# A change to a kernel

A Trainium2 kernel in raw Bass. Each change is traced through the code before it is run; then its result is given, and at the end why.

## The inputs

From the reference program:

~~~python
D_MODEL = 1024
BATCH = 1
SEQ = 1024
DEPTH = 2
GRID_W = 64
CTX_LEN = 256
CONV_DIM = 1024
CONV_WIDTH = 3
MLSTM_HEADS = 4
MLSTM_HEAD_DIM = 256
MLSTM_DIM = MLSTM_HEADS * MLSTM_HEAD_DIM
MLSTM_CHUNK = 64
MLSTM_K_SCALE = MLSTM_HEAD_DIM ** -0.5
NEG_INIT = -1e30
MLA_HEADS = 16
QK_NOPE_DIM = 128
QK_ROPE_DIM = 64
V_HEAD_DIM = 128
Q_LORA_RANK = 384
KV_LORA_RANK = 256
MLA_DIM = MLA_HEADS * V_HEAD_DIM
MLA_SCALE = (QK_NOPE_DIM + QK_ROPE_DIM) ** -0.5
ROPE_BASE = 10000.0
Q_BLOCK = 128
EVEN_IN_SIZES = (CONV_DIM, CONV_DIM, CONV_DIM, CONV_DIM, MLSTM_DIM, MLSTM_DIM, MLSTM_DIM, MLSTM_DIM, MLSTM_DIM, 4 * MLSTM_HEADS)
EVEN_IN_DIM = 4 * CONV_DIM + 5 * MLSTM_DIM + 4 * MLSTM_HEADS
EVEN_MIX_DIM = CONV_DIM + MLSTM_DIM
ODD_IN_SIZES = (Q_LORA_RANK, KV_LORA_RANK, QK_ROPE_DIM, MLA_DIM)
ODD_IN_DIM = Q_LORA_RANK + KV_LORA_RANK + QK_ROPE_DIM + MLA_DIM
N_EVEN = (DEPTH + 1) // 2
N_ODD = DEPTH // 2
LN_EPS = 1e-5
RMS_EPS = 1e-6
_drawn_inputs = setup_inputs
def setup_inputs(seed: int = 0) -> dict:
    key = jax.random.key(seed)
    ks = jax.random.split(key, 20)
    def nrm(k, shape, s):
        return jax.random.normal(k, shape, jnp.float32) * s
    i_bias = nrm(ks[10], (N_EVEN, 2, 1, MLSTM_HEADS), 0.1)
    f_bias = jnp.linspace(3.0, 6.0, MLSTM_HEADS, dtype=jnp.float32) + nrm(ks[11], (N_EVEN, 2, 1, MLSTM_HEADS), 0.1)
    return {
        'x': nrm(ks[0], (BATCH, SEQ, D_MODEL), 1.0),
        'c': nrm(ks[1], (BATCH, D_MODEL), 1.0),
        'ctx': nrm(ks[2], (BATCH, CTX_LEN, D_MODEL), 1.0),
        'c_ctx': nrm(ks[3], (D_MODEL,), 1.0),
        'mod_w': nrm(ks[4], (DEPTH, D_MODEL, 3 * D_MODEL), 0.5 * D_MODEL ** -0.5),
        'mod_b': nrm(ks[5], (DEPTH, 3 * D_MODEL), 0.01),
        'ln_g': 1.0 + nrm(ks[6], (DEPTH, D_MODEL), 0.01),
        'ln_b': nrm(ks[7], (DEPTH, D_MODEL), 0.01),
        'ev_w_in': nrm(ks[8], (N_EVEN, D_MODEL, EVEN_IN_DIM), D_MODEL ** -0.5),
        'ev_conv_w': nrm(ks[9], (N_EVEN, CONV_WIDTH, CONV_DIM), CONV_WIDTH ** -0.5),
        'ev_gate_b': jnp.concatenate([i_bias, f_bias], axis=2).reshape(N_EVEN, 4 * MLSTM_HEADS),
        'ev_w_out': nrm(ks[12], (N_EVEN, EVEN_MIX_DIM, D_MODEL), DEEPNORM_BETA * EVEN_MIX_DIM ** -0.5),
        'od_w_in': nrm(ks[13], (N_ODD, D_MODEL, ODD_IN_DIM), D_MODEL ** -0.5),
        'od_q_norm': 1.0 + nrm(ks[14], (N_ODD, Q_LORA_RANK), 0.01),
        'od_w_uq': nrm(ks[15], (N_ODD, Q_LORA_RANK, MLA_HEADS * (QK_NOPE_DIM + QK_ROPE_DIM)), Q_LORA_RANK ** -0.5),
        'od_kv_norm': 1.0 + nrm(ks[16], (N_ODD, KV_LORA_RANK), 0.01),
        'od_w_ukv': nrm(ks[17], (N_ODD, KV_LORA_RANK, MLA_HEADS * (QK_NOPE_DIM + V_HEAD_DIM)), KV_LORA_RANK ** -0.5),
        'od_w_out': nrm(ks[18], (N_ODD, MLA_DIM, D_MODEL), DEEPNORM_BETA * MLA_DIM ** -0.5),
    }
def setup_inputs(seed=0):
    import zlib
    import numpy as np
    out = dict(_drawn_inputs(seed))
    spreads = {}
    factors = {'ln_g': 4.055,
     'ln_b': 4.193,
     'od_w_in': 2.99,
     'od_q_norm': 8.0,
     'od_w_uq': 8.0,
     'od_kv_norm': 8.0,
     'od_w_ukv': 2.959,
     'od_w_out': 3.004}
    for name, (base, spread) in spreads.items():
        noise = np.random.default_rng([zlib.crc32(name.encode()), seed]).standard_normal(out[name].shape)
        drawn = base * np.exp(spread * noise) if base else spread * noise
        out[name] = __import__('jax').numpy.asarray(drawn.astype(out[name].dtype))
    for name, factor in factors.items():
        out[name] = (out[name] * factor).astype(out[name].dtype)
    return out
~~~

## The kernel

This version passes the check below. Parts that the changes do not touch are left out, as marked.

~~~python
import concourse.bass as bass
from concourse import mybir
from contextlib import ExitStack
import numpy as np
D = 1024
CTX, LAT = 256, 1024
T = CTX + LAT
P = 128
KD = D // P
NT = T // P
NC = CTX // P
HEADS, HD = 4, 256
MIX = 2048
KM = MIX // P
AH, DN, DR = 16, 128, 64
QR, KVR = 384, 256
CHUNKS = [(0, 256), (256, 512), (768, 512)]
NEG = -1e30
# ... lines 19 to 21 left out
K_SCALE = float(HD ** -0.5)
# ... lines 23 to 26 left out
def f(ap):
    return ap.bitcast(F32)
def mm3(nc, out, w, x, first=True, last=True):
    (whi, wlo), (xhi, xlo) = w, x
    nc.tensor.matmul(out, whi, xhi, start=first, stop=False)
    nc.tensor.matmul(out, whi, xlo, start=False, stop=False)
    return nc.tensor.matmul(out, wlo, xhi, start=False, stop=last)
class Space:
# ... lines 35 to 42 left out
    def sb(self, name, shape, dt=F32):
        return self.ctx.enter_context(self.nc.sbuf_tensor(f"{self.tag}_{name}", shape, dt))
    def bank(self, name, banks=1):
        return self.ctx.enter_context(self.nc.psum_tensor(f"{self.tag}_{name}", [P, 512 * banks], F32))
    def sem(self, name):
        self.sems.append(self.nc.alloc_semaphore(name=f"{self.tag}_{name}"))
        return self.sems[-1]
# ... lines 50 to 94 stand in the diff
            return slice(t0, t0 + n)
        def scale(k, j):
            v = 1 if j == 0 else 0
            return mod_col[:, 0, KD + k, v:v + 1], mod_col[:, 0, k, v:v + 1]
        def split_cols(tile, d, g):
# ... lines 100 to 204 stand in the diff
            def columns(k):
                dve.wait_ge(cols_done, k + 1)
                both = b_col[:, 0, :].rearrange("p (h k) -> p h k", h=2)[:, :, k].unsqueeze(2).broadcast_to([P, 2, 2])
                dst = mod_col[:, 0, :, :].rearrange("p (h k) v -> p h k v", h=2)[:, :, k, :]
# ... lines 209 to 217 stand in the diff
                dve.wait_ge(u_hi_ok, piece_at[(k, j)])
                nc.vector.tensor_tensor(u_lo[:, k, span(j)], u_raw[:, k, span(j)], f(u_hi[:, k, span(j)]), ALU.subtract).then_inc(u_lo_d, 1)
            nc.vector.memset(ones[:, :], 1.0).then_inc(ones_ok, 1)
# ... lines 221 to 227 left out
            nc.vector.tensor_tensor(cs[:, :, 2:4], c_silu[:, :, :], f(cs[:, :, 0:2]), ALU.subtract).then_inc(cs_ok, 1)
            w_low(0)
# ... lines 230 to 261 stand in the diff
                if k:
                    pe.wait_ge(col_ok, k)
                for half in range(2):
# ... lines 265 to 290 stand in the diff
            pe.wait_ge(cs_ok, 1)
# ... lines 292 to 311 stand in the diff
        COLS += [D + P * j, 2 * D + P * j, P * j, 3 * D + P * j]
        KIND += ["conv_c", "conv_x", "conv_b", "conv_z"]
# ... lines 314 to 337 left out
    vt_at = numbered((h, j, g) for h in heads for j in range(2) for g in range(3))
    tap_at = numbered((h, j) for h in heads for j in range(2))
# ... lines 340 to 346 stand in the diff
    MOD_SUMS = {(0, 1): 0, (0, 2): 1, (1, 0): 2, (1, 1): 3, (1, 2): 4, (2, 0): 5, (2, 1): 6, (2, 2): 7}
    row_at = numbered((h, v) for h in (0, 3) for v in range(MODS[h][2]))
    with ExitStack() as ctx:
        s = Space(nc, ctx, "v")
        w_raw = keep["w_raw"]
# ... lines 352 to 354 left out
        k_hi = s.sb("kk_hi", [P, 2, T], F32R)
        k_lo_at = next_offset(nc)
        k_lo = s.sb("kk_lo", [P, 2, T], F32R)
# ... lines 358 to 361 left out
        row = {"i": keep["gate_i"], "f": keep["gate_f"]}
        for m, x in enumerate(("e", "b", "m", "keep")):
            row[x] = over(nc, f"v_row_{x}", [R36, T], F32, v_at + 4 * T * m)
# ... lines 365 to 382 stand in the diff
        X, Y = x_bank[:, 0:HD + 2], y_bank[:, 0:HD + 2]
        z_half = [z_bank[:, 512 * j:512 * j + 512] for j in range(2)]
        Z = z_bank[:, :].rearrange("p (j c) -> p j c", c=512)[:, :, 0:HD + 2]
        prep_bank = lambda c: e_bank[:, :] if c % 2 == 0 else z_half[1]
        v_bank = [x_bank[:, :], y_bank[:, :], z_half[0]]
# ... lines 388 to 393 stand in the diff
        vt, vt_hi, vt_ok = s.sem("vt"), s.sem("vt_hi"), s.sem("vt_ok")
        tap1_ok, tap2_ok, tap3_ok = s.sem("tap1_ok"), s.sem("tap2_ok"), s.sem("tap3_ok")
# ... lines 396 to 402 left out
        ht, ht_used = s.sem("ht"), s.sem("ht_used")
        mod_in = [s.sem(f"mod_in{x}") for x in range(3)]
        mod_acc, mod_sum, mod_kept, bias_in, g_out = (s.sem(n) for n in ("mod_acc", "mod_sum", "mod_kept", "bias_in", "g_out"))
        w_src = a["ev_w_in"].rearrange("a (k p) n -> p (a k) n", p=P)
        mix_rows = a["mixT"].rearrange("(j p) t -> j p t", p=P)
        block = ctx.enter_context(nc.Block())
# ... lines 409 to 414 stand in the diff
                return span(buf[0], j)
# ... lines 416 to 423 left out
        def _(sp):
            def load_w(h, t):
# ... lines 426 to 428 left out
                col = COLS[t] + HD * h
# ... lines 430 to 435 left out
            def store(h, which, row, ready):
                sem, count = ready
# ... lines 438 to 440 left out
            def load_mod(h, k):
                layer, col, _ = MODS[h]
                if k >= 3:
                    sp.wait_ge(mod_acc, last_mod(h, k - 3))
                elif h:
                    sp.wait_ge(ht_used, ht_at[(h - 1, 1, 2)])
                sp.dma_start(mw[k % 3][:, :], a["mod_w"][layer, k * P:(k + 1) * P, col:col + D]).then_inc(mod_in[k % 3], 16)
            def load_bias(h):
                layer, col, _ = MODS[h]
                sp.wait_ge(mod_acc, last_mod(h, 5))
                sp.dma_start(mw[2][0:1, :], a["mod_b"][layer:layer + 1, col:col + D]).then_inc(bias_in, 16)
            def store_rows(h):
                layer, _, variants = MODS[h]
# ... lines 454 to 460 stand in the diff
                    load_w(*tiles[tile_no[(h, t)] + 1])
# ... lines 462 to 513 left out
        def _(act):
            def split(h, t):
# ... lines 516 to 519 left out
                nc.scalar.copy(w[n % 2][0][:, :, :], w_raw[:, :, :]).then_inc(w_hi_ok, 1)
            def evacuate(h, t, j):
# ... lines 522 to 525 left out
                src = pj[j][:, 0:n]
# ... lines 527 to 533 stand in the diff
                    else:
                        act.wait_ge(ones_ok, 1)
                    nc.scalar.copy(span(buf[t - 4], j), src).then_inc(pj_free_a, 1)
# ... lines 537 to 579 left out
            def scores_hi(h, n, d):
                act.wait_ge(sw_f_ok, step_at[(h, n, d)])
                nc.scalar.copy(sw[d][0][:, :], wgt[d][n % 2][:, :]).then_inc(sw_hi_ok, 1)
            def after_state(h, n, d):
                c, st = chunk(n, d), (h, n, d)
                col = 4 * d + h
                if n:
                    act.wait_ge(y_done, with_inter[st])
                    nc.scalar.mul(num[d][:, :], Y, gate_col[:, 1, c, col:col + 1]).then_inc(inter_ok, 1)
# ... lines 589 to 596 stand in the diff
                    act.wait_ge(f_log, 2)
                    nc.scalar.activation(row["e"][:, :], row["e"][:, :], ACT.Ln, bias=1.0).then_inc(f_log, 1)
                if (t, j) == (2, 1):
                    act.wait_ge(g_step, 8)
                    nc.scalar.activation(row["f"][:, :], row["f"][:, :], ACT.Exp).then_inc(g_exp, 1)
                    nc.scalar.activation(row["b"][:, :], row["b"][:, :], ACT.Exp).then_inc(g_exp, 1)
# ... lines 603 to 611 stand in the diff
                if tile_no[(h, t)] + 1 < len(tiles):
# ... lines 613 to 632 left out
        def _(dve):
# ... lines 634 to 676 left out
                    nc.vector.tensor_copy(by_chunk("keep"), spread(dec_c)).then_inc(g_step, 1)
# ... lines 678 to 694 left out
            def evacuate(h, t, j):
# ... lines 696 to 714 left out
                else:
# ... lines 716 to 719 left out
                    else:
                        which = (t - 14) // 2
                        dve.wait_ge(pj_free_a, act_free[(h, t - 1, j)])
                        last = nc.vector.scalar_tensor_tensor(span(buf[which], j), span(buf[which], j), 1.0, tan(t, j), ALU.add, ALU.mult)
# ... lines 724 to 796 left out
            def modulation(h):
                layer, col, variants = MODS[h]
                dve.wait_ge(mod_sum, h + 1)
                if col == 2 * D:
                    dve.wait_ge(bias_in, 16 if h == 0 else 32)
                    for v in range(variants):
                        for o in range(2):
                            cols = slice(512 * o, 512 * o + 512)
                            last = nc.vector.tensor_tensor(mw[v][0:1, cols], h_bank[2 * v + o][0:1, :], mw[2][0:1, cols], ALU.add)
                else:
                    half = slice(col // P, col // P + KD)
                    sums = x_bank[:, 0:4 * KD].rearrange("p (v k e) -> p k v e", v=2, e=2)[:, :, :, 0]
                    last = nc.vector.tensor_tensor(mod_col[:, layer, half, :], sums, b_col[:, layer, half].unsqueeze(2).broadcast_to([P, KD, 2]), ALU.add)
                last.then_inc(mod_kept, 1)
            dve.wait_ge(cw_in, 16)
            for h, t in tiles:
# ... lines 813 to 820 left out
                for j in range(3):
                    evacuate(h, t, j)
                    if h == 0:
# ... lines 824 to 830 stand in the diff
                    if n is not None and j == 0:
# ... lines 832 to 850 left out
        def _(pe):
# ... lines 852 to 864 left out
            def v_transposes(h, j):
# ... lines 866 to 870 left out
                for g, (c0, nch) in enumerate(VGROUPS):
                    if j:
                        pe.wait_ge(vt_ok, vt_at[(h, 0, g)])
                    for c in range(nch):
                        col = (c0 + c) * P + (1 if c0 + c < NC else 3)
                        last = nc.tensor.transpose(v_bank[g][:, c * P:(c + 1) * P], buf[j][:, col:col + P], ident[:, :])
                    last.then_inc(vt, 1)
            def prepare(h, c):
                t0, bank = c * P, prep_bank(c)
# ... lines 880 to 882 left out
                elif h:
                    pe.wait_ge(ht_used, ht_at[(h - 1, 1, 2)])
                else:
                    pe.wait_ge(const_ok, 1)
                    pe.wait_ge(g_kept, 10)
# ... lines 888 to 895 stand in the diff
                c, g = chunk(n, d), step_at[st]
                t0, prev = c * P, before(h, n, d)
                if n == 0 and d == 0:
                    pe.wait_ge(ones_ok, 1)
                    pe.wait_ge(vt_ok, vt_at[(h, 1, 2)])
                    pe.wait_ge(prep_ok, prep_at[(h, NT - 1)])
# ... lines 902 to 927 left out
            def modulation_sums(h):
                layer, col, variants = MODS[h]
# ... lines 930 to 935 stand in the diff
                            last = nc.tensor.matmul(h_bank[2 * v + o][0:2, :], ones[:, 0:2], acc[:, v, 512 * o:512 * o + 512], start=True, stop=True)
                else:
                    for v in range(2):
                        for c in range(KD):
                            at = 2 * (KD * v + c)
                            last = nc.tensor.matmul(x_bank[:, at:at + 2], acc[:, v, c * P:(c + 1) * P], ones[:, 0:2], start=True, stop=True)
# ... lines 942 to 957 stand in the diff
                        v_transposes(h, t - 5)
                    if n is not None and j:
                        state(h, n, j - 1)
                if t == NTILE - 1:
                    pe.wait_ge(h_ok, step_at[(h, NT - 1, 1)])
                    for j in range(2):
                        for g, (c0, nch) in enumerate(VGROUPS):
                            if (j, g) == (1, 2):
                                pe.wait_ge(ht_used, ht_at[(h, 0, 0)])
                            bank = h_bank[3 * j + g]
# ... lines 968 to 970 left out
def stage_out(nc, a, keep, layer):
    H = KM // 2
    ident, mod_col = keep["ident"], keep["mod_col"]
    count = NT if layer == 0 else LAT // P
    variant = lambda n: 1 if layer == 0 and n < NC else 0
    src = (a["mixT"] if layer == 0 else a["ogT"]).rearrange("(k p) t -> p k t", p=P)
# ... lines 977 to 979 left out
    w_src = a["ev_w_out" if layer == 0 else "od_w_out"].rearrange("a (k p) n -> k p (a n)", p=P)
    first_row = NC if layer == 0 else 0
    half_at = numbered((n, h) for n in range(count) for h in range(2))
    YB = 3
    with ExitStack() as ctx:
        s = Space(nc, ctx, f"o{layer}")
        w_hi = s.sb("w_hi", [P, KM, D], F32R)
        w_at = next_offset(nc)
        w_lo = s.sb("w_lo", [P, KM, D], F32R)
        w_raw = over(nc, f"o{layer}_w_raw", [P, KM, D], F32, w_at)
# ... lines 990 to 1004 left out
        y_bank = [s.bank(f"y_bank{i}", 2) for i in range(YB)]
        t_bank = [s.bank(f"t_bank{g}") for g in range(2)]
        w_in = [s.sem(f"w_in{k}") for k in range(KM)]
# ... lines 1008 to 1010 left out
        w_hi_ok, w_ok, m_hi_ok, m_ok = s.sem("w_hi_ok"), s.sem("w_ok"), s.sem("m_hi_ok"), s.sem("m_ok")
# ... lines 1012 to 1017 left out
        cols = lambda o: slice(512 * o, 512 * o + 512)
        half = lambda h: slice(H * h, H * h + H)
# ... lines 1020 to 1237 left out
    SLOTS, RING = 3, 5
# ... lines 1239 to 1260 left out
        u_hi = s.sb("u_hi", [P, KD, T], F32R)
        u_at = next_offset(nc)
        u_lo = s.sb("u_lo", [P, KD, T], F32R)
        u_raw = over(nc, "l_u_raw", [P, KD, T], F32, u_at)
        w_hi, w_lo, w_raw = [], [], []
# ... lines 1266 to 1274 left out
        ones, eps = s.sb("ones", [P, P]), s.sb("eps", [P, 1])
        q_gain, kv_gain = s.sb("q_gain", [P, 3]), s.sb("kv_gain", [P, 2])
        pj = [s.bank(f"pj{i}") for i in range(RING)]
        ss = [s.bank(f"ss{i}") for i in range(3)]
        u_in = {x: s.sem(f"u_in{x[0]}{x[1]}") for x in pieces}
        w_in = [s.sem(f"w_in{b}") for b in range(SLOTS)]
        gain_in, rope_in, set_ok = s.sem("gain_in"), s.sem("rope_in"), s.sem("set_ok")
        u_hi_ok, u_ok, w_hi_ok, w_ok, pj_done, sq_ok, ss_done = (s.sem(n) for n in (
            "u_hi_ok", "u_ok", "w_hi_ok", "w_ok", "pj_done", "sq_ok", "ss_done"))
# ... lines 1284 to 1288 left out
        w_src = a["od_w_in"].rearrange("a (k p) n -> p (a k) n", p=P)
# ... lines 1290 to 1292 left out
        bank = lambda op: pj[done_at[op] % RING]
        block = ctx.enter_context(nc.Block())
        def span(j):
            t0, n = CHUNKS[j]
            return slice(t0, t0 + n)
# ... lines 1298 to 1506 left out
def stage_attend(nc, a, keep):
    lq, lkv, kr2, rope, ident = keep["lq"], keep["lkv"], keep["kr2"], keep["rope"], keep["ident"]
# ... lines 1509 to 1512 left out
    RING = 5
# ... lines 1514 to 1537 left out
    at = {op: n + 1 for n, op in enumerate(
        PROLOGUE + [op for h, t in slots for op in values(h, t) + turned_ops(moved(h, t)) + projections(h, t)] + TAIL)}
    with_hi = {op: n + 1 for n, op in enumerate(op for op in at if op[0] in ("T", "kn", "qn", "v"))}
    with ExitStack() as ctx:
        s = Space(nc, ctx, "t")
        qn = [s.pair(f"qn{b}", [P, LAT]) for b in range(2)]
# ... lines 1544 to 1549 stand in the diff
        pt_hi = s.sb("pt_hi", [P, NT, 512], F32R)
# ... lines 1551 to 1555 left out
        bias, total, rec = ([s.sb(f"{n}{x}", [P, 1]) for x in range(2)] for n in ("bias", "total", "rec"))
        S = s.bank("scores", 3)
        ring = [s.bank(f"ring{x}") for x in range(RING)]
        raw_in, w_hi_ok, w_ok = s.sem("raw_in"), s.sem("w_hi_ok"), s.sem("w_ok")
# ... lines 1560 to 1568 left out
        bank = lambda op: ring[at[op] % RING]
# ... lines 1570 to 1656 left out
            def high(op):
                if op[0] not in ("T", "kn", "qn", "v"):
                    return
                act.wait_ge(ring_done, at[op])
                dst, src = place(op, 0)
                if op[0] == "qn":
                    nc.scalar.mul(dst, src, ATT_SCALE).then_inc(ring_hi, 1)
                else:
                    nc.scalar.copy(dst, src).then_inc(ring_hi, 1)
# ... lines 1666 to 1716 left out
            def low(op):
                kind, ps = op[0], bank(op)
                if kind == "qr":
                    p, j = op[1:]
                    HR = DR // 2
                    cols = slice(512 * j, 512 * j + 512)
                    dve.wait_ge(ring_done, at[op])
                    if (p, j) != (0, 0):
                        dve.wait_ge(turn_ok, 2 * p + j)
                    if p and j == 0:
                        dve.wait_ge(qs_ok, 2 * p)
                    nc.vector.tensor_tensor(turn[:, cols], ps[:, :], rope[:, 0, cols], ALU.mult)
                    for r in (0, DR):
                        nc.vector.tensor_tensor(part[r + HR:r + DR, :], ps[r:r + HR, :], rope[r:r + HR, 1, cols], ALU.mult)
                        last = nc.vector.tensor_tensor(part[r:r + HR, :], ps[r + HR:r + DR, :], rope[r + HR:r + DR, 1, cols], ALU.mult)
                    last.then_inc(ring_free, 1)
                elif kind == "PV":
                    h, x = op[1:]
                    dve.wait_ge(ring_done, at[op])
                    dve.wait_ge(zg_in[x], 16 * (h + 1))
                    nc.vector.scalar_tensor_tensor(zg[x][:, :], ps[:, :], 0.5, zg[x][:, :], ALU.mult, ALU.mult).then_inc(ring_free, 1)
                else:
                    dve.wait_ge(ring_hi, with_hi[op])
                    dst, src = place(op, 1)
                    hi = f(place(op, 0)[0])
                    if kind == "qn":
                        nc.vector.scalar_tensor_tensor(dst, src, ATT_SCALE, hi, ALU.mult, ALU.subtract).then_inc(ring_free, 1)
                    else:
                        nc.vector.tensor_tensor(dst, src, hi, ALU.subtract).then_inc(ring_free, 1)
# ... lines 1746 to 1867 left out
def numbered(events):
    return {e: n + 1 for n, e in enumerate(events)}
def over(nc, name, shape, dt, offset):
    return nc.alloc_sbuf_tensor_at(name, shape, dt, offset=offset)
def next_offset(nc):
    return (nc.sbuf_base + 31) // 32 * 32
def constants():
    s, t = np.meshgrid(np.arange(P), np.arange(P), indexing="ij")
    mask = np.stack([np.where(s <= t, 0, NEG), np.where(s >= t, 0, NEG)]).astype(np.float32)
# ... lines 1877 to 1893 left out
def build(nc, a):
    with ExitStack() as ctx:
        s = Space(nc, ctx, "k")
        keep = {
            "ident": s.sb("ident", [P, P]),
            "mod_col": s.sb("mod_col", [P, 2, 2 * KD, 2]),
            "c_silu": s.sb("c_silu", [P, KD, 2]),
            "b_col": s.sb("b_col", [P, 2, 2 * KD]),
            "ones": s.sb("ones", [P, 80]),
# ... lines 1903 to 1905 left out
        with ExitStack() as even:
            se = Space(nc, even, "e")
# ... lines 1908 to 1919 stand in the diff
            stage_even(nc, a, keep)
        stage_out(nc, a, keep, 0)
        with ExitStack() as odd:
# ... lines 1923 to 1938 left out
~~~

## The check

Each version is built for the chip and then run in the instruction-level simulator with its race detector on. The run must end, and the outputs must be finite and agree with the reference within bounds. A version can fail by a data race, a semaphore race, a deadlock, NaN or inf, wrong values, a read of memory that it has not written, or a refusal by the build. The simulator fills memory that was never written with NaN and refuses most reads of bytes that still belong to an earlier tile.

## Change 1, to the kernel above

~~~diff
--- before.py
+++ after.py
@@ -50,45 +50,45 @@
     def pair(self, name, shape):
         return self.sb(name + "_hi", shape, F32R), self.sb(name + "_lo", shape, F32R)
 def stage_modulate(nc, a, keep):
-    SLOTS, R36 = 4, 36
+    SPANS = ((0, 2), (2, 4), (4, 8))
     u_hi, u_lo, mod_col, ident = keep["u_hi"], keep["u_lo"], keep["mod_col"], keep["ident"]
-    gate_i, gate_f = keep["gate_i"], keep["gate_f"]
+    g_pre = keep["g_pre"]
     c_silu, b_col, ones = keep["c_silu"], keep["b_col"], keep["ones"]
     w_first, (wv_hi, wv_lo) = keep["w_raw"], keep["w0"]
     G0 = 4 * D + 5 * D
-    PIECES = [(k, j) for k in range(KD) for j in (2, 0, 1)]
+    ORDER = (1, 2, 0)
+    PIECES = [(k, j) for k in range(KD) for j in ORDER]
     piece_at = numbered(PIECES)
-    by_dve = numbered(x for x in PIECES if x[1] < 2)
+    by_dve = numbered((k, j) for k in range(KD) for j in (0, 1))
     with ExitStack() as ctx:
         s = Space(nc, ctx, "m")
         u_raw = over(nc, "m_u_raw", [P, KD, T], F32, keep["u_lo_at"])
-        x_tok = [s.sb(f"x_tok{n}", [P, D]) for n in range(NT)]
+        x_tok = s.sb("x_tok", [P, NT, D])
         w_hi = [s.sb(f"w_hi{b}", [P, KD, 2 * P], F32R) for b in range(2)]
         w_lo, w_raw = [], []
-        for b in range(SLOTS):
+        for b in range(2):
             at = next_offset(nc)
-            w_lo.append(s.sb(f"w_lo{b}", [P, KD, 2 * P], F32R))
-            w_raw.append(over(nc, f"m_w_raw{b}", [P, KD, 2, P], F32, at))
+            w_lo.append(s.sb(f"w_lo{b}", [P, KD, 2, 2 * P], F32R))
+            w_raw.append(over(nc, f"m_w_raw{b}", [P, KD, 2, 2 * P], F32, at))
         c_row, c_tanh = s.sb("c_row", [2 * KD, P]), s.sb("c_tanh", [2 * KD, P])
         cs = s.sb("cs", [P, KD, 4], F32R)
         sel = s.sb("sel", [4, 2])
         rows = s.sb("rows", [4, 2 * P])
         gw_raw = s.sb("gw_raw", [P, KD, 16])
         gw_hi, gw_lo = s.pair("gw", [P, KD, P])
-        g_pre = s.sb("g_pre", [P, 1])
         tp_bank = [s.bank(f"tp{j}") for j in range(3)]
         gate_bank = [s.bank(f"gate{j}") for j in range(3)]
         r_bank, col_bank = s.bank("r"), s.bank("col")
-        x_in = [[s.sem(f"x_in{h}{j}") for j in range(3)] for h in range(2)]
-        w_in = [s.sem(f"w_in{b}") for b in range(SLOTS)]
+        x_in = [[s.sem(f"x_in{q}{j}") for j in range(3)] for q in range(3)]
+        w_in = [s.sem(f"w_in{q}") for q in range(5)]
         c_in, ident_in, sel_in, b_in, gw_in, pre_in, first_in = (s.sem(n) for n in ("c_in", "ident_in", "sel_in", "b_in", "gw_in", "pre_in", "first_in"))
         c_t, c_s, c_tp, c_ok, cs_hi, cs_ok, b_ok, ones_ok = (s.sem(n) for n in ("c_t", "c_s", "c_tp", "c_ok", "cs_hi", "cs_ok", "b_ok", "ones_ok"))
         w_hi_ok, w_lo_ok, r_done, rows_ok = (s.sem(n) for n in ("w_hi_ok", "w_lo_ok", "r_done", "rows_ok"))
         cols_done, col_ok, tp = (s.sem(n) for n in ("cols_done", "col_ok", "tp"))
         u_hi_ok, u_raw_a, u_raw_d, u_lo_d, u_lo_p = (s.sem(n) for n in ("u_hi_ok", "u_raw_a", "u_raw_d", "u_lo_d", "u_lo_p"))
-        gw_zero, gw_hi_ok, gw_ok, gate_done, first_hi = (s.sem(n) for n in ("gw_zero", "gw_hi_ok", "gw_ok", "gate_done", "first_hi"))
+        gw_zero, gw_hi_ok, gw_ok, first_hi = (s.sem(n) for n in ("gw_zero", "gw_hi_ok", "gw_ok", "first_hi"))
         w_src = a["mod_w"][0].rearrange("(k p) n -> p k n", p=P)
-        h0_src = a["h0"].rearrange("(n p) d -> n p d", p=P)
+        h0_src = a["h0"].rearrange("(n p) d -> p n d", p=P)
         block = ctx.enter_context(nc.Block())
         def span(j):
             t0, n = CHUNKS[j]
@@ -100,105 +100,104 @@
             return tile[:, :, 64 * g + 32 * d:64 * g + 32 * d + 4]
         def raw_cols(d, g):
             return gw_raw[:, :, 8 * d + 4 * g:8 * d + 4 * g + 4]
-        def raw(k):
-            return w_raw[k % SLOTS][:, :, :, :].rearrange("p k h c -> p k (h c)")
+        def slab(tile, k):
+            return tile[(k // 2) % 2][:, :, :, P * (k % 2):P * (k % 2) + P]
+        def high_of(k):
+            return w_hi[k % 2][:, :, :].rearrange("p k (h c) -> p k h c", h=2)
+        arrival = lambda k: k if k < 2 else 1 + k // 2
         @block.sync
         def _(sp):
-            def load_slab(k):
-                if k >= SLOTS:
-                    sp.wait_ge(r_done, k - SLOTS + 1)
+            def load_slab(k, count):
+                if k >= 4:
+                    sp.wait_ge(r_done, k - 2)
                 for half in range(2):
                     c = D * half + P * k
-                    sp.dma_start(w_raw[k % SLOTS][:, :, half, :], w_src[:, :, c:c + P]).then_inc(w_in[k % SLOTS], 16)
-            def load_x(h):
-                for j in (2, 0, 1):
+                    sp.dma_start(w_raw[(k // 2) % 2][:, :, half, P * (k % 2):P * (k % 2) + P * count], w_src[:, :, c:c + P * count]).then_inc(w_in[arrival(k)], 16)
+            def load_x(q):
+                lo, hi = SPANS[q]
+                for j in ORDER:
                     t0, cols = CHUNKS[j]
-                    for n in range(t0 // P, (t0 + cols) // P):
-                        sp.dma_start(x_tok[n][:, 512 * h:512 * h + 512], h0_src[n][:, 512 * h:512 * h + 512]).then_inc(x_in[h][j], 16)
+                    n0, n1 = t0 // P, (t0 + cols) // P
+                    sp.dma_start(x_tok[:, n0:n1, P * lo:P * hi], h0_src[:, n0:n1, P * lo:P * hi]).then_inc(x_in[q][j], 16)
             sp.dma_start(c_row[0:KD, :], a["c"].rearrange("a (k p) -> (a k) p", p=P)).then_inc(c_in, 16)
             sp.dma_start(c_row[KD:2 * KD, :], a["c_ctx"].rearrange("(k p) -> k p", p=P)).then_inc(c_in, 16)
             sp.dma_start(ident[:, :], a["c_ident"]).then_inc(ident_in, 16)
-            load_slab(0)
+            load_slab(0, 1)
             sp.dma_start(sel[:, :], a["c_sel"]).then_inc(sel_in, 16)
             sp.dma_start(b_col[:, :, :], a["mod_b_col"]).then_inc(b_in, 16)
             load_x(0)
-            load_slab(1)
-            load_slab(2)
+            load_slab(1, 1)
             sp.dma_start(gw_raw[:, :, :], a["ev_w_in"].rearrange("a (k p) n -> p (a k) n", p=P)[:, :, G0:G0 + 16]).then_inc(gw_in, 16)
-            load_slab(3)
+            load_slab(2, 2)
             load_x(1)
+            load_slab(4, 2)
+            load_x(2)
+            load_slab(6, 2)
             sp.wait_ge(gw_zero, 1)
             for d in range(2):
                 for g in range(2):
                     c = 8 * d + 4 * g
                     sp.dma_start(g_pre[64 * g + 32 * d:64 * g + 32 * d + 4, :],
                                  a["ev_gate_b"].rearrange("a n -> n a")[c:c + 4, :]).then_inc(pre_in, 16)
-            for k in range(SLOTS, KD):
-                load_slab(k)
             sp.dma_start(w_first[:, :, :], a["ev_w_in"].rearrange("a (k p) n -> p (a k) n", p=P)[:, :, 4 * D:4 * D + P]).then_inc(first_in, 16)
+            sp.wait_ge(pre_in, 64)
         @block.gpsimd
         def _(pool):
             pool.memset(g_pre[:, :], 0.0).then_inc(gw_zero, 1)
             pool.memset(f(gw_hi[:, :, :]), 0.0).then_inc(gw_zero, 1)
             pool.memset(f(gw_lo[:, :, :]), 0.0).then_inc(gw_zero, 1)
             for k in range(KD):
-                for j in (0, 1):
+                for j in (1, 0):
                     pool.wait_ge(u_raw_d, by_dve[(k, j)])
+                    pool.wait_ge(u_hi_ok, piece_at[(k, j)])
                     pool.tensor_tensor(u_lo[:, k, span(j)], u_raw[:, k, span(j)], f(u_hi[:, k, span(j)]), ALU.subtract).then_inc(u_lo_p, 1)
         @block.scalar
         def _(act):
             def high(k, j):
                 sc, sh = scale(k, j)
                 act.wait_ge(tp, piece_at[(k, j)])
-                if j == 2:
-                    act.wait_ge(col_ok, k + 1)
+                if j == 0:
+                    act.wait_ge(u_raw_d, by_dve[(k, 0)])
                 nc.scalar.activation(u_hi[:, k, span(j)], tp_bank[j][:, 0:CHUNKS[j][1]], ACT.Identity, scale=sc, bias=sh).then_inc(u_hi_ok, 1)
             def whole(k, j):
                 sc, sh = scale(k, j)
                 nc.scalar.activation(u_raw[:, k, span(j)], tp_bank[j][:, 0:CHUNKS[j][1]], ACT.Identity, scale=sc, bias=sh).then_inc(u_raw_a, 1)
             def u(k):
+                act.wait_ge(col_ok, k + 1)
+                high(k, 1)
                 high(k, 2)
+                whole(k, 2)
                 high(k, 0)
-                high(k, 1)
-                whole(k, 2)
             def w_high(k):
-                act.wait_ge(w_in[k % SLOTS], 32 * (k // SLOTS + 1))
+                act.wait_ge(w_in[arrival(k)], 32)
                 if k >= 2:
                     act.wait_ge(r_done, k - 1)
-                nc.scalar.copy(w_hi[k % 2][:, :, :], raw(k)).then_inc(w_hi_ok, 1)
-            def gate_rows(m, j):
-                act.wait_ge(gate_done, m + 1)
-                n = CHUNKS[j][1]
-                nc.scalar.activation(gate_i[:, span(j)], gate_bank[j][0:R36, 0:n], ACT.Identity, bias=g_pre[0:R36, :])
-                nc.scalar.activation(gate_f[:, span(j)], gate_bank[j][64:64 + R36, 0:n], ACT.Identity, bias=g_pre[64:64 + R36, :])
+                nc.scalar.copy(high_of(k), slab(w_raw, k)).then_inc(w_hi_ok, 1)
             act.wait_ge(c_in, 32)
             nc.scalar.activation(c_tanh[:, :], c_row[:, :], ACT.Tanh, scale=0.5).then_inc(c_t, 1)
             act.wait_ge(c_ok, 1)
             nc.scalar.copy(cs[:, :, 0:2], c_silu[:, :, :]).then_inc(cs_hi, 1)
             w_high(0)
+            u(0)
             w_high(1)
-            u(0)
-            w_high(2)
             act.wait_ge(gw_in, 16)
             act.wait_ge(gw_zero, 3)
             for d in range(2):
                 for g in range(2):
                     nc.scalar.copy(split_cols(gw_hi, d, g), raw_cols(d, g)).then_inc(gw_hi_ok, 1)
+            w_high(2)
             for k in range(1, KD):
+                u(k)
                 if k + 2 < KD:
                     w_high(k + 2)
                 if k == KD - 2:
                     act.wait_ge(first_in, 16)
                     nc.scalar.copy(wv_hi[:, :, :], w_first[:, :, :]).then_inc(first_hi, 1)
-                u(k)
-            act.wait_ge(pre_in, 64)
-            for m, j in enumerate((2, 0, 1)):
-                gate_rows(m, j)
         @block.vector
         def _(dve):
             def w_low(k):
                 dve.wait_ge(w_hi_ok, k + 1)
-                nc.vector.tensor_tensor(w_lo[k % SLOTS][:, :, :], raw(k), f(w_hi[k % 2][:, :, :]), ALU.subtract).then_inc(w_lo_ok, 1)
+                nc.vector.tensor_tensor(slab(w_lo, k), slab(w_raw, k), f(high_of(k)), ALU.subtract).then_inc(w_lo_ok, 1)
             def row_sums(k):
                 dve.wait_ge(r_done, k + 1)
                 nc.vector.tensor_copy(rows[:, :], r_bank[0:4, 0:2 * P]).then_inc(rows_ok, 1)
@@ -209,9 +208,11 @@
                 nc.vector.tensor_tensor(dst, col_bank[:, 0:4].rearrange("p (h v) -> p h v", v=2), both, ALU.add).then_inc(col_ok, 1)
             def whole(k, j):
                 sc, sh = scale(k, j)
-                dve.wait_ge(u_hi_ok, piece_at[(k, j)])
+                dve.wait_ge(tp, piece_at[(k, j)])
                 if j == 0:
                     dve.wait_ge(col_ok, k + 1)
+                else:
+                    dve.wait_ge(u_hi_ok, piece_at[(k, j)])
                 nc.vector.tensor_scalar(u_raw[:, k, span(j)], tp_bank[j][:, 0:CHUNKS[j][1]], sc, sh, ALU.mult, ALU.add).then_inc(u_raw_d, 1)
             def low(k, j):
                 dve.wait_ge(u_raw_a, k + 1)
@@ -230,32 +231,39 @@
             dve.wait_ge(b_in, 16)
             nc.vector.tensor_scalar(b_col[:, :, KD:2 * KD], b_col[:, :, KD:2 * KD], 1.0, None, ALU.add).then_inc(b_ok, 1)
             dve.wait_ge(b_ok, 1)
+            row_sums(0)
             for k in range(KD):
-                row_sums(k)
-                if k and k + 1 < KD:
-                    w_low(k + 1)
-                if k == KD - 1:
-                    dve.wait_ge(first_hi, 1)
-                    nc.vector.tensor_tensor(wv_lo[:, :, :], w_first[:, :, :], f(wv_hi[:, :, :]), ALU.subtract)
                 columns(k)
                 whole(k, 0)
                 whole(k, 1)
-                low(k, 2)
                 if k == 0:
+                    low(k, 2)
                     w_low(1)
                     for d in range(2):
                         for g in range(2):
                             dve.wait_ge(gw_hi_ok, 2 * d + g + 1)
                             nc.vector.tensor_tensor(split_cols(gw_lo, d, g), raw_cols(d, g), f(split_cols(gw_hi, d, g)), ALU.subtract).then_inc(gw_ok, 1)
+                    row_sums(1)
+                    w_low(2)
+                else:
+                    if k + 1 < KD:
+                        row_sums(k + 1)
+                    low(k, 2)
+                    if k + 2 < KD:
+                        w_low(k + 2)
+                    if k == KD - 2:
+                        dve.wait_ge(first_hi, 1)
+                        nc.vector.tensor_tensor(wv_lo[:, :, :], w_first[:, :, :], f(wv_hi[:, :, :]), ALU.subtract)
         @block.tensor
         def _(pe):
             def row_sums(k):
                 pe.wait_ge(w_lo_ok, k + 1)
                 if k:
                     pe.wait_ge(rows_ok, k)
+                sums = r_bank[0:4, 0:2 * P].rearrange("r (h c) -> r h c", h=2)
                 for kk in range(KD):
-                    nc.tensor.matmul(r_bank[0:4, 0:2 * P], cs[:, kk, :], w_hi[k % 2][:, kk, :], start=kk == 0, stop=False)
-                    last = nc.tensor.matmul(r_bank[0:4, 0:2 * P], cs[:, kk, :], w_lo[k % SLOTS][:, kk, :], start=False, stop=kk == KD - 1)
+                    nc.tensor.matmul(sums, cs[:, kk, :], high_of(k)[:, kk, :, :], start=kk == 0, stop=False)
+                    last = nc.tensor.matmul(sums, cs[:, kk, :], slab(w_lo, k)[:, kk, :, :], start=False, stop=kk == KD - 1)
                 last.then_inc(r_done, 1)
             def columns(k):
                 pe.wait_ge(rows_ok, k + 1)
@@ -265,26 +273,27 @@
                     last = nc.tensor.matmul(col_bank[:, 2 * half:2 * half + 2], rows[0:4, P * half:P * half + P], sel[0:4, :], start=True, stop=True)
                 last.then_inc(cols_done, 1)
             def turn(k, j):
-                if k in (0, 4):
-                    pe.wait_ge(x_in[k // 4][j], 16 * (CHUNKS[j][1] // P))
+                for q, (lo, hi) in enumerate(SPANS):
+                    if k == lo:
+                        pe.wait_ge(x_in[q][j], 16)
                 if k:
                     if j == 2:
                         pe.wait_ge(u_raw_a, k)
+                    elif j == 1:
+                        pe.wait_ge(u_raw_d, by_dve[(k - 1, 1)])
                     else:
-                        pe.wait_ge(u_raw_d, by_dve[(k - 1, j)])
+                        pe.wait_ge(u_hi_ok, piece_at[(k - 1, 0)])
                 t0, cols = CHUNKS[j]
                 for c in range(cols // P):
-                    last = nc.tensor.transpose(tp_bank[j][:, c * P:(c + 1) * P], x_tok[t0 // P + c][:, k * P:(k + 1) * P], ident[:, :])
+                    last = nc.tensor.transpose(tp_bank[j][:, c * P:(c + 1) * P], x_tok[:, t0 // P + c, k * P:(k + 1) * P], ident[:, :])
                 last.then_inc(tp, 1)
             def gates(k, j):
                 n = CHUNKS[j][1]
                 if j == 2:
                     pe.wait_ge(u_lo_d, k + 1)
                 else:
-                    pe.wait_ge(u_lo_p, 2 * k + j + 1)
-                last = mm3(nc, gate_bank[j][:, 0:n], (gw_hi[:, k, :], gw_lo[:, k, :]), (u_hi[:, k, span(j)], u_lo[:, k, span(j)]), k == 0, k == KD - 1)
-                if k == KD - 1:
-                    last.then_inc(gate_done, 1)
+                    pe.wait_ge(u_lo_p, 2 * k + (1 if j else 2))
+                mm3(nc, gate_bank[j][:, 0:n], (gw_hi[:, k, :], gw_lo[:, k, :]), (u_hi[:, k, span(j)], u_lo[:, k, span(j)]), k == 0, k == KD - 1)
             pe.wait_ge(ident_in, 16)
             pe.wait_ge(c_s, 1)
             nc.tensor.transpose(col_bank[:, 0:2 * KD], c_tanh[:, :], ident[0:2 * KD, 0:2 * KD]).then_inc(c_tp, 1)
@@ -292,20 +301,20 @@
             pe.wait_ge(sel_in, 16)
             for k in range(KD):
                 row_sums(k)
-                for j in (2, 0, 1):
+                for j in ORDER:
                     turn(k, j)
                 if k == 1:
                     pe.wait_ge(gw_ok, 4)
                 if k:
-                    for j in (2, 0, 1):
+                    for j in ORDER:
                         gates(k - 1, j)
                 columns(k)
-            for j in (2, 0, 1):
+            for j in ORDER:
                 gates(KD - 1, j)
 def stage_even(nc, a, keep):
     u_hi, u_lo, ident, gate_col, buf = keep["u_hi"], keep["u_lo"], keep["ident"], keep["gate_col"], keep["buf"]
     R36 = 36
-    mod_col, c_silu, b_col, ones = keep["mod_col"], keep["c_silu"], keep["b_col"], keep["ones"]
+    mod_col, c_silu, b_col, ones, g_pre = keep["mod_col"], keep["c_silu"], keep["b_col"], keep["ones"], keep["g_pre"]
     COLS = [4 * D, 4 * D + P, 5 * D, 5 * D + P, 6 * D, 6 * D + P]
     KIND = ["q", "q", "k", "k", "v", "v"]
     for j in range(2):
@@ -340,7 +349,7 @@
     ht_at = numbered((h, j, g) for h in heads for j in range(2) for g in range(3))
     stores = [(h, x) for h in heads for x in ("conv0", "conv1", "out0", "out1")]
     store_at = numbered(stores)
-    MODS = {0: (0, 2 * D, 2), 1: (1, 0, 2), 2: (1, D, 2), 3: (1, 2 * D, 1)}
+    MODS = {0: (1, 2 * D, 1), 1: (1, 0, 2), 2: (1, D, 2), 3: (0, 2 * D, 2)}
     mod_at = numbered((h, k, v) for h in heads for k in range(KD) for v in range(MODS[h][2]))
     last_mod = lambda h, k: mod_at[(h, k, MODS[h][2] - 1)]
     MOD_LOADS = {0: (0, 1, 2), 1: (3, 4), 2: (5, 6, 7)}
@@ -365,18 +374,19 @@
         mst, dm, mnew, bsum, dec_c = (s.sb(x, [R36, NT]) for x in ("mst", "dm", "mnew", "bsum", "dec_c"))
         h_at = next_offset(nc)
         h_tok = s.sb("h_tok", [P, NT, HD])
-        mw = [over(nc, f"v_mw{x}", [P, D], F32, h_at + 4 * D * x) for x in range(3)]
-        acc = over(nc, "v_acc", [P, 2, D], F32, h_at + 12 * D)
+        k_whole = over(nc, "v_k_whole", [P, 2, T], F32, h_at)
+        mw_at = next_offset(nc)
+        mw = [over(nc, f"v_mw{x}", [P, D], F32, mw_at + 4 * D * x) for x in range(3)]
+        acc = over(nc, "v_acc", [P, 2, D], F32, mw_at + 12 * D)
         c_f32 = [s.sb(f"c_f32{d}", [P, 2, HD + 2]) for d in range(2)]
         c_st = [s.pair(f"c_st{d}", [P, 2, HD + 2]) for d in range(2)]
         kw = [s.pair(f"kw{d}", [P, HD]) for d in range(2)]
-        wgt = [[s.sb(f"wgt{d}{x}", [P, P]) for x in range(2)] for d in range(2)]
         sw = [s.pair(f"sw{d}", [P, P]) for d in range(2)]
         num = [s.sb(f"num{d}", [P, HD + 2]) for d in range(2)]
+        wgt = [[s.sb(f"wgt{d}{x}", [P, P]) for x in range(2)] for d in range(2)]
         den = [s.sb(f"den{d}", [P, 1]) for d in range(2)]
         rec = [s.sb(f"rec{d}", [P, 1]) for d in range(2)]
         mask = s.sb("mask", [P, 2, P], BF16)
-        ident_r = s.sb("ident_r", [P, P], F32R)
         conv_w = s.sb("conv_w", [P, 2 * HEADS, 3])
         pj = [s.bank(f"pj{j}") for j in range(3)]
         x_bank, y_bank, z_bank, e_bank = s.bank("x"), s.bank("y"), s.bank("z", 2), s.bank("e")
@@ -388,6 +398,7 @@
         h_bank = [x_bank[:, :], y_bank[:, :], z_half[0], z_half[1], e_bank[:, :], x_bank[:, :]]
         raw_in, w_hi_ok, w_ok = s.sem("raw_in"), s.sem("w_hi_ok"), s.sem("w_ok")
         const_in, const_ok, ones_ok, cw_in = s.sem("const_in"), s.sem("const_ok"), s.sem("ones_ok"), s.sem("cw_in")
+        gates_ok = s.sem("gates_ok")
         set_ok, f_log, g_step, g_exp, g_turned, g_kept, r_out = (s.sem(n) for n in ("set_ok", "f_log", "g_step", "g_exp", "g_turned", "g_kept", "r_out"))
         pj_done, pj_free_a, pj_free_d, half = (s.sem(n) for n in ("pj_done", "pj_free_a", "pj_free_d", "half"))
         prep_done, prep_ok = s.sem("prep_done"), s.sem("prep_ok")
@@ -409,6 +420,9 @@
         def span(b, j):
             t0, n = CHUNKS[j]
             t0 += 1 if j == 0 else 3
+            return b[:, t0:t0 + n]
+        def span_of(b, j):
+            t0, n = CHUNKS[j]
             return b[:, t0:t0 + n]
         def tan(t, j):
             if t in (9, 13):
@@ -454,7 +468,7 @@
                 sp.wait_ge(mod_kept, h + 1)
                 for v in range(variants):
                     sp.dma_start(a["g_rows"][layer, v:v + 1, :], mw[v][0:1, :]).then_inc(g_out, 16)
-            sp.dma_start(num[0][:, 0:2 * P].rearrange("p (d t) -> p d t", d=2), a["c_mask"].rearrange("d s t -> s d t")).then_inc(const_in, 16)
+            sp.dma_start(h_tok[:, 0, :].rearrange("p (d t) -> p d t", d=2), a["c_mask"].rearrange("d s t -> s d t")).then_inc(const_in, 16)
             sp.dma_start(conv_w[:, :, :], a["conv_t"].rearrange("(m p) w -> p m w", p=P)).then_inc(cw_in, 16)
             for h, t in tiles:
                 if tile_no[(h, t)] + 1 < len(tiles):
@@ -527,7 +541,10 @@
                 if kind == "q":
                     nc.scalar.copy(q_hi[:, t, t0:t0 + n], src).then_inc(half, 1)
                 elif kind == "k":
-                    nc.scalar.mul(k_hi[:, t - 2, t0:t0 + n], src, K_SCALE).then_inc(half, 1)
+                    if h:
+                        act.wait_ge(ht, ht_at[(h - 1, 1, 2)])
+                    nc.scalar.mul(k_hi[:, t - 2, t0:t0 + n], src, K_SCALE)
+                    nc.scalar.mul(k_whole[:, t - 2, t0:t0 + n], src, K_SCALE).then_inc(half, 1)
                 elif kind == "v":
                     if h:
                         act.wait_ge(mix_out, 32 * store_at[(h - 1, "out1")])
@@ -589,8 +606,13 @@
                 if n < NT - 1:
                     act.wait_ge(c_f_ok, with_state[st])
                     nc.scalar.copy(c_st[d][0][:, :, :], c_f32[d][:, :, :]).then_inc(c_hi_ok, 1)
+            def gate_rows(j, bank):
+                n = CHUNKS[j][1]
+                nc.scalar.activation(span_of(row["i"], j), bank[0:R36, 0:n], ACT.Identity, bias=g_pre[0:R36, :])
+                nc.scalar.activation(span_of(row["f"], j), bank[64:64 + R36, 0:n], ACT.Identity, bias=g_pre[64:64 + R36, :]).then_inc(gates_ok, 1)
             def decays(t, j):
                 if (t, j) == (0, 0):
+                    act.wait_ge(gates_ok, 3)
                     nc.scalar.activation(row["e"][:, :], row["f"][:, :], ACT.Abs).then_inc(f_log, 1)
                     act.wait_ge(f_log, 1)
                     nc.scalar.activation(row["e"][:, :], row["e"][:, :], ACT.Exp, scale=-1.0).then_inc(f_log, 1)
@@ -603,9 +625,10 @@
                 if (t, j) == (2, 2):
                     nc.scalar.activation(row["m"][:, :], row["m"][:, :], ACT.Exp, scale=-1.0).then_inc(g_exp, 1)
                     nc.scalar.activation(dec_c[:, :], mst[:, :], ACT.Exp).then_inc(g_exp, 1)
+            for j, bank in enumerate((x_bank, y_bank, z_bank)):
+                gate_rows(j, bank)
             act.wait_ge(const_in, 16)
-            nc.scalar.copy(mask[:, :, :], num[0][:, 0:2 * P].rearrange("p (d t) -> p d t", d=2))
-            nc.scalar.copy(ident_r[:, :], ident[:, :]).then_inc(const_ok, 1)
+            nc.scalar.copy(mask[:, :, :], h_tok[:, 0, :].rearrange("p (d t) -> p d t", d=2)).then_inc(const_ok, 1)
             act.wait_ge(cw_in, 16)
             for h, t in tiles:
                 n = step_of(t)
@@ -824,7 +847,7 @@
                         scans(t, j)
                     if (t, j) in MOD_SUMS:
                         accumulate(h, MOD_SUMS[(t, j)])
-                    if (t, j) == (3, 1):
+                    if (t, j) == (3, 2 if h else 1):
                         modulation(h)
                     for c in PREPARED.get((t, j), ()):
                         prepared(h, c)
@@ -888,8 +911,7 @@
                 for j in range(2):
                     mm3(nc, bank[:, 0:P], (k_hi[:, j, t0:t0 + P], k_lo[:, j, t0:t0 + P]), (q_hi[:, j, t0:t0 + P], q_lo[:, j, t0:t0 + P]), j == 0, j == 1)
                 for j in range(2):
-                    nc.tensor.matmul(bank[:, (1 + j) * P:(2 + j) * P], k_hi[:, j, t0:t0 + P], ident_r[:, :], start=True, stop=False)
-                    last = nc.tensor.matmul(bank[:, (1 + j) * P:(2 + j) * P], k_lo[:, j, t0:t0 + P], ident_r[:, :], start=False, stop=True)
+                    last = nc.tensor.transpose(bank[:, (1 + j) * P:(2 + j) * P], k_whole[:, j, t0:t0 + P], ident[:, :])
                 last.then_inc(prep_done, 1)
             def state(h, n, d):
                 st = (h, n, d)
@@ -930,6 +952,8 @@
                 pe.wait_ge(mod_acc, last_mod(h, KD - 1))
                 if h:
                     pe.wait_ge(ht_used, ht_at[(h - 1, 1, 2)])
+                else:
+                    pe.wait_ge(gates_ok, 3)
                 if col == 2 * D:
                     for v in range(variants):
                         for o in range(2):
@@ -942,16 +966,17 @@
                 last.then_inc(mod_sum, 1)
             for h, t in tiles:
                 n = step_of(t)
-                if t == 4:
-                    pe.wait_ge(mod_kept, h + 1)
                 if (h, t) == (0, 4):
+                    pe.wait_ge(mod_kept, 1)
                     gate_columns()
                 if tile_no[(h, t)]:
                     pe.wait_ge(w_ok, tile_no[(h, t)])
                 for j in range(3):
                     project(h, t, j)
-                    if (t, j) == (3, 0):
+                    if (t, j) == (3, 1 if h else 0):
                         modulation_sums(h)
+                    if h and (t, j) == (4, 0):
+                        pe.wait_ge(mod_kept, h + 1)
                     for c in PREPARED.get((t, j), ()):
                         prepare(h, c)
                     if t in (5, 6) and j == 1:
@@ -1544,6 +1569,7 @@
         qs = [s.sb(f"qs{b}", [P, LAT], F32R) for b in range(2)]
         kn = [s.pair(f"kn{b}", [P, T]) for b in range(2)]
         v = s.pair("v", [P, NT, 2 * DN])
+        s.sb("gap", [P, 64])
         w_raw = s.sb("w_raw", [P, 3 * (DN + DR)])
         wq, wr, wk = s.pair("wq", [P, 3, 2, DN]), s.pair("wr", [P, 3, 2 * DR]), s.pair("wk", [P, 2, 2, 2 * DN])
         prob = [s.sb(f"prob{x}", [P, T]) for x in range(2)]
@@ -1908,12 +1934,14 @@
             keep["u_hi"] = se.sb("u_hi", [P, KD, T], F32R)
             keep["u_lo_at"] = next_offset(nc)
             keep["u_lo"] = se.sb("u_lo", [P, KD, T], F32R)
+            keep["g_pre"] = se.sb("g_pre", [P, 1])
             keep["gate_col"] = se.sb("gate_col", [P, 5, NT, 8])
             keep["buf"] = []
             for n in ("gate_i", "gate_f"):
                 at = next_offset(nc)
                 keep["buf"].append(se.sb(f"buf_{n}", [P, T + 4]))
                 keep[n] = over(nc, f"e_{n}", [36, T], F32, at)
+            se.sb("gap", [P, 88])
             keep["w_raw"] = se.sb("w_raw", [P, KD, P])
             keep["w0"] = se.pair("w0", [P, KD, P])
             stage_modulate(nc, a, keep)
~~~

### Trace

1. Hunks in order.
 - `stage_modulate`: `x_tok` becomes one tensor. The slab ring changes from four 8192 B slots to two 16384 B slots holding slab pairs. `x_in` is 3x3 and `w_in` has 5. `g_pre` moves to `keep`, and `gate_done` and the gate rows are removed. Piece order is (1, 2, 0).
 - SP, Pool, ACT, DVE and PE bodies: loads by `SPANS`, new reader order on the `tp` banks, new DVE order, strided slab operands.
 - `stage_even`: takes `g_pre`; `MODS[0]` and `MODS[3]` swap; `k_whole` lies over `h_tok`; `mw`/`acc` move behind `h_tok`; `wgt` moves after `num`; `ident_r` goes; `gates_ok` is new; mask staging moves from `num[0]` to `h_tok[:, 0, :]`.
 - ACT writes `k_whole` and reads the gate sums from `x_bank`, `y_bank`, `z_bank`. DVE and PE modulation points shift for h > 0. PE transposes `k_whole`.
 - `stage_attend` gets a 256 B gap; `build` gets `g_pre` and a 352 B gap.

2. Slab ring. `arrival` gives k = 0..7 the indices 0, 1, 2, 2, 3, 3, 4, 4. Each load call posts two DMAs, so 32 per semaphore, and ACT waits for 32 each time. Slabs 0 and 1 use disjoint columns of slot 0, and 2 and 3 use slot 1. `load_slab(4, 2)` waits `r_done` 2, after sums 0 and 1 have read slot 0. `load_slab(6, 2)` waits 4, after slabs 2 and 3. Each semaphore belongs to one load, so no partial count can be mistaken.

3. Can SP starve PE behind those waits? `r_done` 2 needs slabs 0 and 1 and `x_in[0]`, all issued earlier. `r_done` 4 needs slab 3 and turns 0..2, whose x spans 0 and 1 precede. `load_x(2)`, needed by `turn(4, ...)`, is issued before the wait for 4. The `w_first` load comes after it, and ACT asks for it only at k = 6. No cycle.

4. Slab operands. `w_lo` and `w_raw` share the layout [P, 8, 2, 256]; `slab` gives [P, 8, 2, 128] at the same bytes, so the subtraction stays in place element by element. That is three free dimensions. `high_of(k)` reshapes [P, 8, 256] alike. The matmul takes [P, 2, 128] moving and writes 256 fp32 columns of `r_bank`, within one bank. `w_high(k)` waits `r_done` k-1, so `w_hi[k % 2]` is free of slab k-2.

5. The `tp` banks. Bank 0: DVE `whole(k, 0)` reads after `tp` 3k+3; ACT `high(k, 0)` waits `by_dve[(k, 0)]` = 2k+1; PE rewrites after `u_hi_ok` for (k-1, 0). Bank 1: ACT reads first, DVE waits `u_hi_ok`, and PE waits `u_raw_d` 2k for (k-1, 1). Bank 2: only ACT reads, and PE waits `u_raw_a` k. The Trainium skill's PSUM page says two engines on one bank and quadrant collide even when both read; these waits separate all pairs.

6. Pool counts. Pool order is (k, 1) then (k, 0), giving `u_lo_p` 2k+1 and 2k+2; `gates` waits `2 * k + (1 if j else 2)`, which agrees. Pool's new `u_hi_ok` wait is needed because (k, 0) high now comes after whole; it is present.

7. Walk the engines for deadlock.
 - k = 0: DVE takes sums 0, columns 0, both wholes, `low(0, 2)`, `w_low(1)`, the gate weights, `row_sums(1)`, `w_low(2)`. ACT does `w_high(0)`, `u(0)`, `w_high(1)`, the gate copies, `w_high(2)`. `row_sums(1)` on PE needs only `w_lo_ok` 2 and `rows_ok` 1, and `w_high(2)` needs `r_done` 1.
 - k = 1: DVE `row_sums(2)` needs PE sums 2, which needs `w_lo_ok` 3, already given, and `columns(1)`, which needs `rows_ok` 2 and `gw_ok` 4, also given. PE's preceding `gates(0)` has `low(0, 2)`.
 - k = 6: sums 7, `low(6, 2)`, then `first_hi` after ACT's `u(6)`. `rows` is rewritten only after DVE's own `cols_done` wait. It flows.

8. Gate sums across stages. Modulate allocates tp 0-2, gate 3-5, r 6, col 7. Even allocates pj 0-2, x 3, y 4, z 5-6, e 7. The enumeration x, y, z thus matches j = 0, 1, 2. Nothing writes those bytes under the new names, but the last PE sums lie before the block's end and PSUM data stays. Whether the checker objects to the new name is unseen; raw tensors carry no slot release. The first PE writer in even is `modulation_sums(0)`, and it has the new `gates_ok` 3 wait; `gate_columns` and `prepare` follow it. `g_pre` is complete because SP ends on `sp.wait_ge(pre_in, 64)`.

9. Rows. `span_of(row["i"], j)` uses unpadded columns, right for a [36, T] tensor. Three increments meet `gates_ok` 3 before `decays` at (0, 0), and DVE reads follow `f_log`/`g_exp`. The DVE scan waits are left out.

10. `k_whole` is 10240 B, and `h_tok` is 10 * 256 * 4 = 10240 B, so it fits exactly. For h > 0 ACT waits `ht` of the previous head's last transpose. `h_tok` writes of the same head come from steps, and state n = 0 waits `prep_ok` for chunk 9, after all `k_whole` reads. `half` is now incremented by the second of two ACT instructions in FIFO order, covering `k_hi` too. Mask staging in `h_tok` is read by ACT before ACT writes `k_whole`.

11. The transpose has fp32 input, fp32 identity and fp32 output, as with `x_tok`. It follows the closed score group in the bank; clearing bits leaves that data. The token-major k is now the whole scaled value, accurate enough.

12. `mw` and `acc` take 20480 B from `mw_at`. Behind it lie c_f32 4160, c_st 8320, kw 4096, sw 2048 (18624) and num 2112 (20736) with 32 B padding. Overlay ends inside `num[1]`; `wgt` is beyond. Loads for h > 0 wait the last `ht_used`, after the previous head's `h_ok`. Steps of head h start after `mod_kept`. For h > 0, PE waits it at (4, 0), after DVE gives it at (3, 2), which needs sums from (3, 1): no cycle. Preparation cannot be earlier than t = 4, since for h = 0 it needs `g_kept` after `gate_columns`.

13. Does `store_rows` still read `mw[0]` when `c_f32` is written? That is now the overlap, at heads 0 and 3; before it was `h_tok`. Who waits `g_out`, and before which write, is left out. Its totals change from 32, 48 to 16, 48, but `row_at` is derived from `MODS`, which suggests derived counts. Layer 0 rows now come at head 3 with two variants in x, y, z0, z1, freed before chunk preparation by the `mod_kept` wait. Open, not a proven fault.

14. Space. In modulate: visible keep and even tensors about 107776 B, stage 101024 B, together 208800 B against about 212,800 B. The three hidden keep lines must fit about 4,000 B; growth is only about 352 B. Attend grows 256 B; its total cannot be formed.

15. Weighing: nothing printed fails. The riskiest new access is ACT's read of `x_bank`/`y_bank`/`z_bank`, closed by bank order and `pe.wait_ge(gates_ok, 3)`. The residual risk is the unseen `g_out` wait against `c_f32`, a race if misplaced. The forecast is a pass.

Verdict before the run: it passes the check (chance of passing: 73 in 100).

### Result

The version read memory that it had not written, or went out of bounds.

~~~text
RuntimeError: Attempt to read data for psum tensor v_x (id: 12) accessed memory that's potentially conflicting with
  - m_gate0 (line 46, 
~~~

## Trying a fix

Step 8 found this read and left it unsettled: whether the checker objects to the new name. It does. The read names `v_x`, and bank 3 still belongs to `m_gate0`; `y_bank` and `z_bank` have the same slip with gate1 and gate2. The message is cut after "line 46,". One set of tensors must serve both stages.

~~~diff
--- before.py
+++ after.py
@@ -78,6 +78,6 @@
         gw_hi, gw_lo = s.pair("gw", [P, KD, P])
         tp_bank = [s.bank(f"tp{j}") for j in range(3)]
-        gate_bank = [s.bank(f"gate{j}") for j in range(3)]
-        r_bank, col_bank = s.bank("r"), s.bank("col")
+        gate_bank = [keep["x_bank"][:, :], keep["y_bank"][:, :], keep["z_bank"][:, 0:512]]
+        r_bank, col_bank = keep["z_bank"][:, 512:1024], s.bank("col")
         x_in = [[s.sem(f"x_in{q}{j}") for j in range(3)] for q in range(3)]
         w_in = [s.sem(f"w_in{q}") for q in range(5)]
@@ -390,5 +390,5 @@
         conv_w = s.sb("conv_w", [P, 2 * HEADS, 3])
         pj = [s.bank(f"pj{j}") for j in range(3)]
-        x_bank, y_bank, z_bank, e_bank = s.bank("x"), s.bank("y"), s.bank("z", 2), s.bank("e")
+        x_bank, y_bank, z_bank, e_bank = keep["x_bank"], keep["y_bank"], keep["z_bank"], s.bank("e")
         X, Y = x_bank[:, 0:HD + 2], y_bank[:, 0:HD + 2]
         z_half = [z_bank[:, 512 * j:512 * j + 512] for j in range(2)]
@@ -1943,4 +1943,5 @@
                 keep[n] = over(nc, f"e_{n}", [36, T], F32, at)
             se.sb("gap", [P, 88])
+            keep["x_bank"], keep["y_bank"], keep["z_bank"] = se.bank("x"), se.bank("y"), se.bank("z", 2)
             keep["w_raw"] = se.sb("w_raw", [P, KD, P])
             keep["w0"] = se.pair("w0", [P, KD, P])
~~~

The gate sums are now written and read through the same three tensors, which live until both stages end. Four shared banks plus tp 3 and col 1 make 8, and four plus pj 3 and e 1 make 8. The row sums take the second bank of z, apart from the third gate's bank. SBUF is unchanged. The main remaining risk is the unseen `g_out` wait against `c_f32`, a race which the first fault would have hidden. Chance of passing: 77 in 100.

The patched version passed the check.

The run confirms that shared tensors remove the refused read and that no further fault shows in this check; the patched version was not run on a chip. The patch removes the ownership fault: writer and reader now name one tensor, with no added wait and no part of the change given up. For a chip it mends nothing that is shown to be wrong: the same matmuls write the sums and the same ACT calls read them, in other banks, so the patch makes the check quiet by giving the bytes one owner. The sums now lie in banks 0 to 2 instead of 3 to 5. The `g_out` worry in the forecast was a guess at left-out lines, and no race appeared.

## Why change 1 failed

The check's description decides the case: it refuses most reads of bytes that still belong to an earlier tile, and an equal bank number does not pass ownership on. ACT's `gate_rows` calls read `v_x`, `v_y` and `v_z` before anything has been written under those names. Before the change, `gate_rows` read `gate_bank[j]` inside `stage_modulate`, the stage that had allocated and written it, so no read crossed an allocation.

Likely only the checker objects. The Trainium skill's PSUM page says that data persists, even across executes, and the last gate matmuls precede the end of the first block. That the block's end orders PE before ACT is taken from the structure and is not run on a chip.

The trace in hindsight. Step 8 went wrong. It found the exact access, computed the aliasing, wrote "Nothing writes those bytes under the new names", and called the checker's view of the new name unseen. It then set the doubt aside with "raw tensors carry no slot release". That was assumed, against the check as printed. Step 15 then wrote "nothing printed fails", named this very read as the riskiest and closed it by bank order and `pe.wait_ge(gates_ok, 3)`. The bank order only shows that the bytes are the same, and the wait orders the later PE overwrite; neither says under which tensor the bytes were written.

Step 7's counts are right: PE sums 1 needs `w_lo_ok` 2 and sums 2 needs 3. Step 13's open `g_out` question is no fault that the run shows: the patched version keeps the same `mw` and `c_f32` layout and passes.

To carry over. When a change moves a read, of PSUM or of SBUF, into a later stage that allocates its own tensors over the same bytes, check that the bytes were written through the tensor that the read names; for most reads, equal addresses and correct semaphores do not satisfy this checker.
